# A change to a kernel

A Trainium2 kernel in Tile. Each change is traced through the code before it is run; then its result is given, and at the end why.

## The inputs

From the reference program:

~~~python
D_MODEL = 1024
BATCH = 1
SEQ = 1024
DEPTH = 2
N_META = 16
MIX_WIDTH = D_MODEL
DIFF_WIDTH = MIX_WIDTH // 2
FOX_WIDTH = MIX_WIDTH - DIFF_WIDTH
DIFF_QK_DIM = 64
DIFF_V_DIM = 2 * DIFF_QK_DIM
DIFF_HEADS = DIFF_WIDTH // DIFF_V_DIM
FOX_HEAD_DIM = 64
FOX_HEADS = FOX_WIDTH // FOX_HEAD_DIM
ROPE_THETA = 10000.0
Q_BLOCK = 128
NORM_EPS = 1e-6
SPLITS = (DIFF_HEADS * 2 * DIFF_QK_DIM, DIFF_HEADS * 2 * DIFF_QK_DIM, DIFF_WIDTH, DIFF_WIDTH,
          FOX_WIDTH, FOX_WIDTH, FOX_WIDTH, FOX_WIDTH, FOX_HEADS)
PROJ_WIDTH = sum(SPLITS)
kernel_name = 'hymba_diff_fox_hybrid'
_drawn_inputs = setup_inputs
def setup_inputs(seed: int = 0) -> dict:
    key = jax.random.key(seed)
    ks = jax.random.split(key, 14)
    f32 = jnp.float32
    x = jax.random.normal(ks[0], (BATCH, SEQ, D_MODEL), f32)
    meta_tokens = jax.random.normal(ks[1], (N_META, D_MODEL), f32)
    norm_g = 1.0 + 0.02 * jax.random.normal(ks[2], (DEPTH, D_MODEL), f32)
    w_in = jax.random.normal(ks[3], (DEPTH, D_MODEL, PROJ_WIDTH), f32) * D_MODEL ** -0.5
    b_forget = (jnp.linspace(1.0, 6.0, FOX_HEADS, dtype=f32)[None, :]
                + 0.1 * jax.random.normal(ks[4], (DEPTH, FOX_HEADS), f32))
    lam_q1 = 0.1 * jax.random.normal(ks[5], (DEPTH, DIFF_QK_DIM), f32)
    lam_k1 = 0.1 * jax.random.normal(ks[6], (DEPTH, DIFF_QK_DIM), f32)
    lam_q2 = 0.1 * jax.random.normal(ks[7], (DEPTH, DIFF_QK_DIM), f32)
    lam_k2 = 0.1 * jax.random.normal(ks[8], (DEPTH, DIFF_QK_DIM), f32)
    subln_g = 1.0 + 0.02 * jax.random.normal(ks[9], (DEPTH, DIFF_WIDTH), f32)
    w_out = jax.random.normal(ks[10], (DEPTH, MIX_WIDTH, D_MODEL), f32) * MIX_WIDTH ** -0.5
    final_g = 1.0 + 0.02 * jax.random.normal(ks[11], (D_MODEL,), f32)
    return {'x': x, 'meta_tokens': meta_tokens, 'norm_g': norm_g, 'w_in': w_in,
            'b_forget': b_forget, 'lam_q1': lam_q1, 'lam_k1': lam_k1, 'lam_q2': lam_q2,
            'lam_k2': lam_k2, 'subln_g': subln_g, 'w_out': w_out, 'final_g': final_g}
def setup_inputs(seed=0):
    import zlib
    import numpy as np
    out = dict(_drawn_inputs(seed))
    spreads = {}
    factors = {'norm_g': 2.963, 'subln_g': 6.469, 'final_g': 2.827}
    for name, (base, spread) in spreads.items():
        noise = np.random.default_rng([zlib.crc32(name.encode()), seed]).standard_normal(out[name].shape)
        drawn = base * np.exp(spread * noise) if base else spread * noise
        out[name] = __import__('jax').numpy.asarray(drawn.astype(out[name].dtype))
    for name, factor in factors.items():
        out[name] = (out[name] * factor).astype(out[name].dtype)
    return out
~~~

## The kernel

This version passes the check below. Parts that the changes do not touch are left out, as marked.

~~~python
import math
from contextlib import ExitStack
import numpy as np
import concourse.bass as bass
import concourse.tile as tile
from concourse import mybir
from concourse.masks import make_identity
from concourse.mybir import AxisListType as AX
from concourse._compat import with_exitstack
F32 = mybir.dt.float32
F32R = mybir.dt.float32r
BF16 = mybir.dt.bfloat16
I32 = mybir.dt.int32
AF = mybir.ActivationFunctionType
ALU = mybir.AluOpType
P = 128
NM = 16
SEQ = 1024
L = NM + SEQ
D = 1024
KT = D // P
NB = SEQ // P
NEG = -1.0e30
EPS = 1e-6
DEPTH = 2
ST = 4
def bcast_rows(ap, n):
    return bass.AP(tensor=ap.tensor, offset=ap.offset, ap=[[0, n]] + list(ap.ap))
@with_exitstack
def hybrid_kernel(ctx: ExitStack, tc: tile.TileContext, x, meta, norm_g, w_in, b_forget,
                  lam_q1, lam_k1, lam_q2, lam_k2, subln_g, w_out, final_g, cos_t, sin_t, out):
    nc = tc.nc
    PS = bass.MemoryType.PSUM
    x2 = x[0]
    out2 = out[0]
    const = ctx.enter_context(tc.tile_pool(name="const", bufs=1))
    wp = ctx.enter_context(tc.tile_pool(name="wp", bufs=3))
    vp = ctx.enter_context(tc.tile_pool(name="vp", bufs=2))
    stk = ctx.enter_context(tc.tile_pool(name="stk", bufs=2))
    big = ctx.enter_context(tc.tile_pool(name="big", bufs=4))
    ptp = ctx.enter_context(tc.tile_pool(name="ptp", bufs=2))
    sm = ctx.enter_context(tc.tile_pool(name="sm", bufs=6))
    dr = ctx.enter_context(tc.tile_pool(name="dr", bufs=1, space=bass.MemoryType.DRAM))
    ps_j = ctx.enter_context(tc.tile_pool(name="ps_j", bufs=2, space=PS))
    ps_s = ctx.enter_context(tc.tile_pool(name="ps_s", bufs=3, space=PS))
    ps_t = ctx.enter_context(tc.tile_pool(name="ps_t", bufs=2, space=PS))
    ps_o = ctx.enter_context(tc.tile_pool(name="ps_o", bufs=1, space=PS))
    def f32(ap):
        return ap.bitcast(F32) if ap.dtype == F32R else ap
    def dma(dst, src):
        nc.sync.dma_start(out=f32(dst), in_=f32(src))
    def pj(nm="pj"):
        return ps_j.tile([P, 512], F32, name=nm, tag="pj")
    def pss():
        return ps_s.tile([P, 512], F32, name="pss")
    def pt():
        return ps_t.tile([P, 512], F32, name="pt")
    def po():
        return ps_o.tile([P, 512], F32, name="po")
    def st(name):
        return big.tile([P, L], F32, name=name, tag="st", bufs=ST)
    def et(name):
        return big.tile([P, L], F32, name=name, tag="e", bufs=4)
    def q2t(name, dt=F32R):
        return big.tile([P, L], dt, name=name, tag="q2", bufs=2)
    ident = const.tile([P, P], F32, name="ident")
    make_identity(nc, ident)
    identb = const.tile([P, P], BF16, name="identb")
    make_identity(nc, identb)
    mask = const.tile([P, P], BF16, name="mask")
    nc.gpsimd.memset(mask, 0.0)
    nc.gpsimd.affine_select(out=mask, in_=mask, compare_op=ALU.is_ge, fill=NEG, base=0,
                            pattern=[[-1, P]], channel_multiplier=1)
    ones = const.tile([P, P], F32, name="ones")
    nc.vector.memset(ones, 1.0)
    epst = const.tile([P, 1], F32, name="epst")
    nc.vector.memset(epst, EPS)
    rawm_d = const.tile([P, 96], F32, name="rawm_d")
    nc.vector.memset(rawm_d, 0.0)
    nlam = const.tile([P, DEPTH], F32, name="nlam")
    gsc = const.tile([P, DEPTH, 4], F32, name="gsc")
    bft = const.tile([8, DEPTH], F32, name="bft")
    dma(bft, b_forget.rearrange("l h -> h l"))
    dma(gsc, subln_g.rearrange("l (h p) -> p l h", p=P))
    lamv = big.tile([P, 4, DEPTH, 64], F32, name="lamv", tag="st", bufs=ST)
    for i, v in enumerate((lam_q1, lam_k1, lam_q2, lam_k2)):
        dma(lamv[:, i], bcast_rows(v, P))
    lamp = big.tile([P, 2, DEPTH, 64], F32, name="lamp", tag="st", bufs=ST)
    nc.vector.tensor_tensor(out=lamp, in0=lamv[:, 0::2], in1=lamv[:, 1::2], op=ALU.mult)
    lams = const.tile([P, 2, DEPTH], F32, name="lams")
    nc.vector.tensor_reduce(out=lams, in_=lamp, axis=AX.X, op=ALU.add)
    nc.scalar.activation(lams, lams, AF.Exp)
    nc.vector.tensor_tensor(out=nlam, in0=lams[:, 1], in1=lams[:, 0], op=ALU.subtract)
    for l in range(DEPTH):
        li = 0.8 - 0.6 * math.exp(-0.3 * l)
        nc.vector.tensor_scalar(out=nlam[:, l:l + 1], in0=nlam[:, l:l + 1], scalar1=-li, scalar2=None, op0=ALU.add)
        nc.vector.tensor_scalar(out=gsc[:, l], in0=gsc[:, l], scalar1=0.5 * (1.0 - li), scalar2=None, op0=ALU.mult)
    XTh = const.tile([P, KT, L], F32R, name="XTh")
    XTl = const.tile([P, KT, L], F32R, name="XTl")
    h1 = dr.tile([L, D], F32, name="h1")
    ms = [dr.tile([P, L], F32, name=f"ms{j}") for j in range(8)]
    augq = dr.tile([8, 4, L], F32, name="augq")
    augk = dr.tile([8, 4, L], F32, name="augk")
    onesr = big.tile([8, L], F32R, name="onesr", tag="st", bufs=ST)
    nc.vector.tensor_copy(onesr[:, 0:512], ones[0:8, 0:1].broadcast_to([8, 512]))
    nc.vector.tensor_copy(onesr[:, 512:L], ones[0:8, 0:1].broadcast_to([8, L - 512]))
    for r in (0, 1):
        dma(augq[:, r], onesr)
        dma(augk[:, 2 + r], onesr)
    def blk(b):
        return (0, NM) if b == 0 else (NM + P * (b - 1), P)
    def rsqrt(dst, v, n, m, tmp):
        iy = dst[:n, :m].bitcast(I32)
        nc.vector.tensor_scalar(out=iy, in0=v[:n, :m].bitcast(I32), scalar1=1, scalar2=None,
                                op0=ALU.logical_shift_right)
        nc.vector.tensor_scalar(out=iy, in0=iy, scalar1=-1.0, scalar2=1597463007.0, op0=ALU.mult, op1=ALU.add)
        for _ in range(3):
            nc.vector.scalar_tensor_tensor(out=tmp[:n, :m], in0=dst[:n, :m], scalar=-0.5, in1=dst[:n, :m],
                                           op0=ALU.mult, op1=ALU.mult)
            nc.vector.tensor_tensor(out=tmp[:n, :m], in0=tmp[:n, :m], in1=v[:n, :m], op=ALU.mult)
            nc.vector.scalar_tensor_tensor(out=dst[:n, :m], in0=tmp[:n, :m], scalar=1.5, in1=dst[:n, :m],
                                           op0=ALU.add, op1=ALU.mult)
    def rms_rows(hb, n, gb, dst):
        ss = sm.tile([P, 8], F32, name="ss", tag="ss", bufs=4)
        nc.scalar.activation(dst[:n], hb[:n], AF.Square, accum_out=ss[:n, 0:1])
        nc.vector.tensor_scalar(out=ss[:n, 1:2], in0=ss[:n, 0:1], scalar1=1.0 / D, scalar2=EPS,
                                op0=ALU.mult, op1=ALU.add)
        rsqrt(ss[:, 2:3], ss[:, 1:2], n, 1, ss[:, 3:4])
        nc.vector.scalar_tensor_tensor(out=dst[:n], in0=hb[:n], scalar=ss[:n, 2:3], in1=gb[:n],
                                       op0=ALU.mult, op1=ALU.mult)
    def build_u(b, hb, gb):
        t0, n = blk(b)
        u = st("u")
        rms_rows(hb, n, gb, u[:, :D])
        for a in range(2):
            ps = pt()
            psv = ps[:, :4 * n].rearrange("p (k t) -> p k t", k=4)
            for k in range(4):
                nc.tensor.transpose(psv[:, k], u[:n, (4 * a + k) * P:(4 * a + k + 1) * P], ident[:n, :n])
            hv = XTh[:, 4 * a:4 * a + 4, t0:t0 + n]
            nc.scalar.copy(hv, psv)
            nc.vector.tensor_tensor(out=XTl[:, 4 * a:4 * a + 4, t0:t0 + n], in0=psv,
                                    in1=hv.bitcast(F32), op=ALU.subtract)
    def load_w(l, col):
        his, los = [], []
        for hf in range(2):
            raw = wp.tile([P, 4, P], F32, name="wraw", tag="wraw", bufs=2)
            dma(raw, w_in[l, 512 * hf:512 * hf + 512, col:col + P].rearrange("(k p) c -> p k c", p=P))
            for qt in range(2):
                r = raw[:, 2 * qt:2 * qt + 2]
                hi = wp.tile([P, 2, P], F32R, name="whi", tag="whi", bufs=6)
                nc.gpsimd.tensor_scalar(out=hi, in0=r, scalar1=1.0, scalar2=1.0, op0=ALU.mult, op1=ALU.mult)
                lo = wp.tile([P, 2, P], F32R, name="wlo", tag="wlo", bufs=6)
                nc.gpsimd.tensor_tensor(out=lo, in0=r, in1=hi.bitcast(F32), op=ALU.subtract)
                his.append(hi)
                los.append(lo)
        return his, los
    CH_ALL = [(0, 348), (348, 346), (694, 346)]
    CH_REAL = [(NM, 512), (NM + 512, 512)]
    CH_BLK = [(0, NM + 2 * P), (NM + 2 * P, 3 * P), (NM + 5 * P, 3 * P)]
    def proj(l, col, chunks, evac):
        his, los = load_w(l, col)
        for t0, n in chunks:
            ps = pj(f"pj_{l}_{col}")
            cnt = 0
            for k in range(KT):
                hi, lo = his[k // 2][:, k % 2, :], los[k // 2][:, k % 2, :]
                for w, xx in ((hi, XTh), (lo, XTh), (hi, XTl)):
                    nc.tensor.matmul(ps[:, :n], lhsT=w, rhs=xx[:, k, t0:t0 + n],
                                     start=(cnt == 0), stop=(cnt == 23))
                    cnt += 1
            evac(ps, t0, n)
            yield 24 * n / 2370.0
    def forget(l):
        raw = wp.tile([P, KT, 8], F32, name="wf", tag="wraw", bufs=2)
        dma(raw, w_in[l, :, 4096:4104].rearrange("(k p) c -> p k c", p=P))
        A, B = [], []
        for qt in range(4):
            a = wp.tile([P, 2, P], F32R, name="wfa", tag="whi", bufs=6)
            b = wp.tile([P, 2, P], F32R, name="wfb", tag="wlo", bufs=6)
# ... lines 181 to 190 left out
        for t0, n in CH_ALL:
# ... lines 192 to 202 left out
        X, E = xl[0:8], e[0:8]
# ... lines 204 to 206 left out
        nc.scalar.activation(E, E, AF.Exp, scale=-1.0)
# ... lines 208 to 211 left out
        nc.scalar.activation(t, ln, AF.Exp, scale=-1.0)
# ... lines 213 to 232 left out
    def unit_cols(j):
        base = (128 * j) if j < 4 else (2048 + 128 * (j - 4))
        return base, base + 512, base + 1024, base + 1536
    def unit_proj(l, j, U, tabs):
        diff = j < 4
        cq, ck, cv, _ = unit_cols(j)
        tq = 0 if l == 0 else NM
        ch_q = CH_ALL if l == 0 else CH_REAL
        U.diff, U.j, U.l, U.tq = diff, j, l, tq
        lowhalf, tophalf = slice(0, 64), slice(64, 128)
        halves = (lowhalf, tophalf)
        def project(col, chunks, t_lo, scale, split):
            if not diff:
                def ev(ps, t0, n):
                    split(ps, 0, scale, t0, n)
                yield from proj(l, col, chunks, ev)
                return
            raw = st("raw")
            def ev(ps, t0, n):
                nc.scalar.activation(raw[:, t0:t0 + n], ps[:, :n], AF.Copy, scale=scale)
            yield from proj(l, col, chunks, ev)
            sw = st("sw")
            for a, b in ((0, 32), (32, 0), (64, 96), (96, 64)):
                dma(sw[a:a + 32, t_lo:], raw[b:b + 32, t_lo:])
            nc.vector.tensor_tensor(out=raw[:, t_lo:], in0=raw[:, t_lo:], in1=tabs[0][:, t_lo:], op=ALU.mult)
            nc.gpsimd.tensor_tensor(out=sw[:, t_lo:], in0=sw[:, t_lo:], in1=tabs[1][:, t_lo:], op=ALU.mult)
            nc.vector.tensor_tensor(out=raw[:, t_lo:], in0=raw[:, t_lo:], in1=sw[:, t_lo:], op=ALU.add)
            split(raw, t_lo, 1.0, t_lo, L - t_lo)
        def sub(dst, src, scale, hi):
            if scale == 1.0:
                nc.vector.tensor_tensor(out=dst, in0=src, in1=hi.bitcast(F32), op=ALU.subtract)
            else:
                nc.vector.scalar_tensor_tensor(out=dst, in0=src, scalar=scale, in1=hi.bitcast(F32),
                                               op0=ALU.mult, op1=ALU.subtract)
        def hi_part(dst, src, scale):
            if scale == 1.0:
                nc.scalar.copy(dst, src)
            else:
                nc.scalar.activation(dst, src, AF.Copy, scale=scale)
        U.K1 = [stk.tile([P, L], F32R, name=f"k{m}") for m in range(2)]
        def split_k(src, c0, scale, t0, n):
            for m in range(2):
                x = src[halves[m], c0:c0 + n]
                hi = U.K1[m][halves[m], t0:t0 + n]
                hi_part(hi, x, scale)
                sub(U.K1[m][halves[1 - m], t0:t0 + n], x, scale, hi)
        yield from project(ck, CH_ALL, 0, 1.0, split_k)
        U.Qa = [stk.tile([P, L], F32R, name=f"qa{m}") for m in range(2)]
        if diff:
            ql = stk.tile([P, L], F32R, name="ql", tag="ql")
            U.Qb = [ql[halves[m]] for m in range(2)]
            U.Kb = [U.K1[m][halves[m]] for m in range(2)]
            lo_at = halves
        else:
            k2 = [stk.tile([P, L], F32R, name="k2a", tag="ql"), q2t("k2b")]
            q2 = [st("q2").bitcast(F32R) for m in range(2)]
            for m in range(2):
                dma(k2[m][0:64], U.K1[m][halves[m]])
                dma(k2[m][64:68], augk[2 * (j - 4) + m])
                dma(q2[m][64:68, tq:], augq[2 * (j - 4) + m, :, tq:])
            U.Qb = [q2[m][0:68] for m in range(2)]
            U.Kb = [k2[m][0:68] for m in range(2)]
            lo_at = (lowhalf, lowhalf)
        def split_q(src, c0, scale, t0, n):
            for m in range(2):
                x = src[halves[m], c0:c0 + n]
                hi = U.Qa[m][halves[m], t0:t0 + n]
                hi_part(hi, x, scale)
                sub((ql if diff else q2[m])[lo_at[m], t0:t0 + n], x, scale, hi)
        yield from project(cq, ch_q, tq, 0.125, split_q)
        for m in range(2):
            dma(U.Qa[m][halves[1 - m], tq:], U.Qa[m][halves[m], tq:])
        V = vp.tile([P, NB, 2, P], F32R, name="V")
        V4 = V.rearrange("p b a (c d) -> p b (a c) d", d=64)
        Vm = vp.tile([96, 2, P], F32R, name="Vm")
        def evv(ps, t0, n):
            vr = big.tile([P, 512], F32, name="vr", tag="ck", bufs=2)
            nc.scalar.activation(vr[:, :n], ps[:, :n], AF.Copy, scale=1.0 if diff else 0.5)
            tok = t0
            if t0 == 0:
                rm3 = rawm_d.rearrange("p (r c) -> p r c", r=3)
                for r in ((0, 1, 2) if diff else (0, 1)):
                    nc.vector.tensor_copy(rm3[:, r, 0:NM], vr[:, 0:NM])
                ps = pj("vt")
                nc.tensor.transpose(ps[0:96, 0:P], rawm_d, ident)
                if diff:
                    nc.scalar.copy(Vm[:, 0, :], ps[0:96, 0:P])
                    nc.vector.tensor_tensor(out=Vm[32:64, 0, :], in0=ps[32:64, 0:P],
                                            in1=Vm[32:64, 0, :].bitcast(F32), op=ALU.subtract)
                else:
                    Vm4 = Vm.rearrange("p a (c d) -> p (a c) d", d=64)
                    src = ps[0:96, 0:P].rearrange("p (m d) -> p m d", m=2)
                    nc.scalar.copy(Vm4[:, 0::3, :], src)
                    nc.vector.tensor_tensor(out=Vm4[:, 1:3, :], in0=src, in1=Vm4[:, 0::3, :].bitcast(F32),
                                            op=ALU.subtract)
                tok = NM
            b0 = (tok - NM) // P
            nb = (t0 + n - tok) // P
            ps = pj("vt")
            for b in range(nb):
                o = tok + b * P - t0
                nc.tensor.transpose(ps[:, b * P:(b + 1) * P], vr[:, o:o + P], ident)
            if diff:
                hv, lv = V[:, b0:b0 + nb, 0, :], V[:, b0:b0 + nb, 1, :]
                src = ps[:, :nb * P].rearrange("p (b d) -> p b d", d=P)
            else:
                hv, lv = V4[:, b0:b0 + nb, 0::3, :], V4[:, b0:b0 + nb, 1:3, :]
                src = ps[:, :nb * P].rearrange("p (b m d) -> p b m d", m=2, d=64)
            nc.scalar.copy(hv, src)
            nc.vector.tensor_tensor(out=lv, in0=src, in1=hv.bitcast(F32), op=ALU.subtract)
        yield from proj(l, cv, CH_BLK, evv)
        U.V, U.Vm = V, Vm
    def unit_gate(l, U, from_dram):
        tq = U.tq
        cz = unit_cols(U.j)[3]
        if from_dram:
            OT = big.tile([P, L], F32, name="otl", tag="ot", bufs=2)
            dma(OT[:, tq:], ms[U.j][:, tq:])
        else:
            OT = U.OT
        def evz(ps, t0, n):
            gt = big.tile([P, 512], F32, name="gt", tag="ck", bufs=2)
            nc.scalar.activation(gt[:, :n], ps[:, :n], AF.Tanh, scale=0.5)
            nc.vector.scalar_tensor_tensor(out=gt[:, :n], in0=gt[:, :n], scalar=1.0,
                                           in1=ps[:, :n], op0=ALU.add, op1=ALU.mult)
            nc.vector.tensor_tensor(out=OT[:, t0:t0 + n], in0=OT[:, t0:t0 + n], in1=gt[:, :n], op=ALU.mult)
        yield from proj(l, cz, CH_ALL if l == 0 else CH_REAL, evz)
        dma(ms[U.j][:, tq:], OT[:, tq:])
    def scores(U, m, i):
        t = NM + P * i
        W = NM + P * (i + 1)
# ... lines 364 to 367 left out
        else:
            chs = [(0, 348), (348, 346), (694, 346)]
        s = sm.tile([P, 8], F32, name="sst", tag="sst", bufs=8)
        E = et("E")
        pts = []
        for c, (c0, n) in enumerate(chs):
            ps = pss()
            nn = max(n, 256)
            nc.tensor.matmul(ps[:, :nn], lhsT=U.Qa[m][:, t:t + P], rhs=U.K1[m][:, c0:c0 + nn],
                             start=True, stop=False)
            last = c == len(chs) - 1
            nc.tensor.matmul(ps[:, :nn], lhsT=U.Qb[m][:, t:t + P], rhs=U.Kb[m][:, c0:c0 + nn],
                             start=False, stop=not last)
            if last:
                nc.tensor.matmul(ps[:, n - P:n], lhsT=identb, rhs=mask, start=False, stop=True)
            nc.vector.tensor_reduce(out=s[:, c:c + 1], in_=ps[:, :n], axis=AX.X, op=ALU.max, negate=True)
            pts.append((ps, c0, n))
        nch = len(chs)
        if nch > 1:
            nc.vector.tensor_reduce(out=s[:, 0:1], in_=s[:, 0:nch], axis=AX.X, op=ALU.min)
        for c, (ps, c0, n) in enumerate(pts):
            nc.scalar.activation(E[:, c0:c0 + n], ps[:, :n], AF.Exp, bias=s[:, 0:1], accum_out=s[:, 4 + c:5 + c])
        if nch > 1:
            nc.vector.tensor_reduce(out=s[:, 4:5], in_=s[:, 4:4 + nch], axis=AX.X, op=ALU.add)
        nc.vector.reciprocal(out=s[:, 7:8], in_=s[:, 4:5])
        return E, s[:, 7:8], W
    def probs(U, hd, i):
        if U.diff:
            E1, r1, W = scores(U, 0, i)
            E2, r2, _ = scores(U, 1, i)
            nc.vector.tensor_tensor(out=r2, in0=r2, in1=nlam[:, U.l:U.l + 1], op=ALU.mult)
            nc.gpsimd.tensor_scalar(out=E2[:, :W], in0=E2[:, :W], scalar1=r2, scalar2=1.0, op0=ALU.mult, op1=ALU.mult)
            nc.vector.scalar_tensor_tensor(out=E1[:, :W], in0=E1[:, :W], scalar=r1, in1=E2[:, :W],
                                           op0=ALU.mult, op1=ALU.add)
            return E1
        E, r, W = scores(U, hd, i)
        nc.gpsimd.tensor_scalar(out=E[:, :W], in0=E[:, :W], scalar1=r, scalar2=1.0, op0=ALU.mult, op1=ALU.mult)
        return E
    def finish_o(U, hd, ps, t0, n):
        OT = U.OT
        if U.diff:
            nc.scalar.copy(OT[:, t0:t0 + n], ps[:, :n])
            sq = ptp.tile([P, 256], F32, name="sq", tag="pm")
# ... lines 411 to 419 left out
        else:
            a = 64 * hd
            b = 64 - a
            tmp = ptp.tile([P, 256], F32, name="otmp", tag="pm")
            nc.scalar.copy(tmp[a:a + 64, :n], ps[b:b + 64, :n])
            nc.vector.tensor_tensor(out=OT[a:a + 64, t0:t0 + n], in0=ps[a:a + 64, :n], in1=tmp[a:a + 64, :n],
                                    op=ALU.add)
    def split_pt(ps, hi, lo):
        nc.scalar.copy(hi, ps)
        nc.vector.tensor_tensor(out=lo, in0=ps, in1=hi.bitcast(F32), op=ALU.subtract)
    def pv_meta(U, hd, o, pm, n, first, last):
        kk = 96 if U.diff else 64
        nc.tensor.matmul(o[:, :n], lhsT=U.Vm[0:kk, hd, :], rhs=pm[0:kk, :n], start=first, stop=last)
    def split_meta(U, ps, n):
        pm = ptp.tile([96, 256], F32R, name="pm")
        nc.scalar.copy(pm[0:32, :n], ps[0:32, :n])
        b = 32
        if U.diff:
            nc.scalar.copy(pm[32:64, :n], ps[0:32, :n])
            b = 64
        nc.vector.tensor_tensor(out=pm[b:b + 32, :n], in0=ps[0:32, :n], in1=pm[0:32, :n].bitcast(F32),
                                op=ALU.subtract)
        return pm
    def pv(U, hd, o, kb, hi, lo, last):
        if U.diff:
            nc.tensor.matmul(o[:, :256], lhsT=U.V[:, kb, 0, :], rhs=hi, start=False, stop=False)
            nc.tensor.matmul(o[:, :256], lhsT=U.V[:, kb, 1, :], rhs=hi, start=False, stop=False)
            nc.tensor.matmul(o[:, :256], lhsT=U.V[:, kb, 0, :], rhs=lo, start=False, stop=last)
        else:
            nc.tensor.matmul(o[:, :256], lhsT=U.V[:, kb, hd, :], rhs=hi, start=False, stop=False)
            nc.tensor.matmul(o[:, :256], lhsT=U.V[:, kb, hd, :], rhs=lo, start=False, stop=last)
    def attend_meta(U):
        s = sm.tile([P, 8], F32, name="sst", tag="sst", bufs=8)
        pm2 = sm.tile([16, 2, 32], F32, name="pm2", tag="pm2", bufs=2)
        nc.vector.memset(pm2, 0.0)
        for m in range(2):
            ps = pss()
            nc.tensor.matmul(ps[:, 0:NM], lhsT=U.Qa[m][:, 0:P], rhs=U.K1[m][:, 0:NM], start=True, stop=False)
            nc.tensor.matmul(ps[:, 0:NM], lhsT=U.Qb[m][:, 0:P], rhs=U.Kb[m][:, 0:NM], start=False, stop=False)
            nc.tensor.matmul(ps[:, 0:NM], lhsT=identb, rhs=mask[:, 0:NM], start=False, stop=True)
            nc.vector.tensor_reduce(out=s[0:16, m:m + 1], in_=ps[0:16, 0:NM], axis=AX.X, op=ALU.max, negate=True)
            nc.scalar.activation(pm2[:, m, 0:16], ps[0:16, 0:NM], AF.Exp, bias=s[0:16, m:m + 1],
                                 accum_out=s[0:16, 2 + m:3 + m])
        nc.vector.reciprocal(out=s[0:16, 4:6], in_=s[0:16, 2:4])
        if U.diff:
            nc.vector.tensor_tensor(out=s[0:16, 5:6], in0=s[0:16, 5:6], in1=nlam[0:16, U.l:U.l + 1], op=ALU.mult)
        for m in range(2):
            nc.vector.tensor_scalar(out=pm2[:, m, 0:16], in0=pm2[:, m, 0:16], scalar1=s[0:16, 4 + m:5 + m],
                                    scalar2=None, op0=ALU.mult)
        if U.diff:
            nc.vector.tensor_tensor(out=pm2[:, 0, 0:16], in0=pm2[:, 0, 0:16], in1=pm2[:, 1, 0:16], op=ALU.add)
        for hd in range(1 if U.diff else 2):
            ps = pt()
            nc.tensor.transpose(ps[0:32, 0:16], pm2[:, hd], ident[0:16, 0:16])
            pm = split_meta(U, ps, 16)
            o = po()
            pv_meta(U, hd, o, pm, 16, True, True)
            finish_o(U, hd, o, 0, 16)
    def attend(U, park):
        U.OT = big.tile([P, L], F32, name="OT", tag="ot", bufs=2)
        if U.diff:
            U.vr = sm.tile([P, 3, 12], F32, name="vr_", tag="subn", bufs=2)
# ... lines 482 to 485 left out
        for c in range(4):
            for hd in range(nh):
# ... lines 488 to 497 left out
                for g in range(c):
# ... lines 499 to 503 left out
                    hi = ptp.tile([P, 512], F32R, name="pth", bufs=3)
                    lo = ptp.tile([P, 512], F32R, name="ptl", bufs=2)
# ... lines 506 to 515 left out
                hi = ptp.tile([P, 512], F32R, name="pth", bufs=3)
                lo = ptp.tile([P, 512], F32R, name="ptl", bufs=2)
# ... lines 518 to 526 left out
        tq = U.tq
        OT = U.OT
# ... lines 529 to 549 left out
    def drain(g):
        for _ in g:
            pass
    def weave(ga, gb, ta, tb):
        a = b = 0.0
        da = db = False
        while not (da and db):
# ... lines 557 to 561 left out
            else:
                try:
                    b += next(gb)
                except StopIteration:
                    db = True
    gb = st("gb")[:, :D]
    dma(gb, bcast_rows(norm_g[0], P))
    for b in range(NB + 1):
        t0, n = blk(b)
        hb = et("hb")[:, :D]
        dma(hb[:n], meta if b == 0 else x2[P * (b - 1):P * b])
        build_u(b, hb, gb)
    for l in range(DEPTH):
        tabs = (q2t("cos", F32), q2t("sin", F32))
        dma(tabs[0], cos_t)
        dma(tabs[1], sin_t)
        units = [Unit() for _ in range(8)]
        drain(unit_proj(l, 0, units[0], tabs))
        drain(forget(l))
        for j in range(8):
# ... lines 582 to 586 left out
            else:
                drain(attend(units[j], False))
                for jj in range(4, 8):
                    drain(unit_gate(l, units[jj], jj < 7))
        tq = 0 if l == 0 else NM
        for j in range(8):
            mt = st("mt")
            dma(mt[:, tq:], ms[j][:, tq:])
            nc.scalar.copy(XTh[:, j, tq:], mt[:, tq:])
            nc.vector.tensor_tensor(out=XTl[:, j, tq:], in0=mt[:, tq:], in1=XTh[:, j, tq:].bitcast(F32),
                                    op=ALU.subtract)
        slots = [(t, stk) for t in ("k0", "k1", "qa0", "qa1", "ql") for _ in range(2)] + [("q2", big)] * 2 + [("e", big)] * 4
        nb_ = {"e": 4}
        wo = []
        si = 0
        for k in range(KT):
            raw = st("wor")
            dma(raw[:, :D], w_out[l, P * k:P * k + P, :])
            pair = []
            for _ in range(2):
                tg, pl = slots[si]
                si += 1
                pair.append(pl.tile([P, L], F32R, name=f"wo_{tg}", tag=tg, bufs=nb_.get(tg, 2)))
            nc.scalar.copy(pair[0][:, :D], raw[:, :D])
            nc.gpsimd.tensor_tensor(out=pair[1][:, :D], in0=raw[:, :D], in1=pair[0][:, :D].bitcast(F32), op=ALU.subtract)
            wo.append(pair)
        gb = st("gb")[:, :D]
        dma(gb, bcast_rows(norm_g[l + 1] if l + 1 < DEPTH else final_g, P))
        blocks = list(range(NB + 1)) if l == 0 else list(range(1, NB + 1))
        for b in blocks:
            t0, n = blk(b)
            hb = st("hb")[:, :D]
            if l == 0:
                dma(hb[:n], meta if b == 0 else x2[P * (b - 1):P * b])
            else:
                dma(hb[:n], h1[t0:t0 + n])
            m0 = t0
            for hf in range(2):
                ps = pj() if hf == 0 else pss()
                cnt = 0
                for k in range(KT):
                    for w, xx in ((0, XTh), (1, XTh), (0, XTl)):
                        nc.tensor.matmul(ps, lhsT=xx[:, k, m0:m0 + P], rhs=wo[k][w][:, 512 * hf:512 * hf + 512],
                                         start=(cnt == 0), stop=(cnt == 23))
                        cnt += 1
                nc.vector.tensor_tensor(out=hb[:n, 512 * hf:512 * hf + 512], in0=ps[:n],
                                        in1=hb[:n, 512 * hf:512 * hf + 512], op=ALU.add)
            if l == 0:
                if b > 0:
                    dma(h1[t0:t0 + n], hb[:n])
                build_u(b, hb, gb)
            else:
                o = st("fo")[:, :D]
                rms_rows(hb, n, gb, o)
                dma(out2[P * (b - 1):P * b], o)
_INS = ['x', 'meta_tokens', 'norm_g', 'w_in', 'b_forget', 'lam_q1', 'lam_k1', 'lam_q2', 'lam_k2',
        'subln_g', 'w_out', 'final_g']
_OUTS = [((1, SEQ, D), 'float32')]
def rope_tables():
    half = 32
    inv = (np.float32(10000.0) ** (-np.arange(half, dtype=np.float32) / np.float32(half))).astype(np.float32)
    ang = (np.arange(L, dtype=np.float32)[:, None] * inv[None, :]).astype(np.float32).astype(np.float64)
    cos = np.cos(ang).astype(np.float32).T
    sin = np.sin(ang).astype(np.float32).T
    return (np.ascontiguousarray(np.concatenate([cos, cos, cos, cos])),
            np.ascontiguousarray(np.concatenate([-sin, sin, -sin, sin])))
def kernel(**inputs):
# ... lines 654 to 660 left out
    for name, a in named:
        arrays[f"in_{name}_dram"] = a
        args.append(nc.dram_tensor(f"in_{name}_dram", a.shape, mybir.dt.from_np(a.dtype), kind="ExternalInput").ap())
    for i, (shape, dtype) in enumerate(_OUTS):
        dt = mybir.dt.from_np(np.dtype(dtype))
        args.append(nc.dram_tensor(f"out_{i}_dram", shape, dt, kind="ExternalOutput").ap())
# ... lines 667 to 671 left out
~~~

## The check

Each version is built for the chip and then run in the instruction-level simulator with its race detector on. The run must end, and the outputs must be finite and agree with the reference within bounds. A version can fail by a data race, a semaphore race, a deadlock, NaN or inf, wrong values, a read of memory that it has not written, or a refusal by the build. The simulator fills memory that was never written with NaN and refuses most reads of bytes that still belong to an earlier tile. Tile gives a tile its slot at its first write; tiles of one tag take their slots in the order in which the code first writes them, while other ready work may be reordered; a deadlock over slots is found when the kernel is built. The race detector takes semaphore waits and drains, with what follows from them, as order. Queue order serves between TensorE's matmuls and transposes, except in the row-tile case below; on another engine it does not order a compute instruction's write after an earlier compute instruction's read, whatever the distance. It also counts as data races, when nothing orders them, two engines on one PSUM bank and 32-partition quadrant, reads included; two matmuls from different row tiles of one tiling mode into one bank and quadrant; and two Pool instructions in which different Q7 cores both read or both write the same 16 partitions, the cores being counted from each operand's start partition. A wait on an engine's compute instruction covers its earlier compute instructions. Most reads of SBUF or PSUM bytes last written under another tensor's name are refused, padding included.

## Change 1, to the kernel above

~~~diff
--- before.py
+++ after.py
@@ -65,48 +65,45 @@
         return big.tile([P, L], dt, name=name, tag="q2", bufs=2)
     ident = const.tile([P, P], F32, name="ident")
     make_identity(nc, ident)
-    identb = const.tile([P, P], BF16, name="identb")
-    make_identity(nc, identb)
-    mask = const.tile([P, P], BF16, name="mask")
+    mask = const.tile([P, 4 * P], BF16, name="mask")
     nc.gpsimd.memset(mask, 0.0)
-    nc.gpsimd.affine_select(out=mask, in_=mask, compare_op=ALU.is_ge, fill=NEG, base=0,
-                            pattern=[[-1, P]], channel_multiplier=1)
+    nc.gpsimd.affine_select(out=mask, in_=mask, compare_op=ALU.is_ge, fill=NEG, base=3 * P,
+                            pattern=[[-1, 4 * P]], channel_multiplier=1)
     ones = const.tile([P, P], F32, name="ones")
     nc.vector.memset(ones, 1.0)
-    epst = const.tile([P, 1], F32, name="epst")
-    nc.vector.memset(epst, EPS)
     rawm_d = const.tile([P, 96], F32, name="rawm_d")
     nc.vector.memset(rawm_d, 0.0)
-    nlam = const.tile([P, DEPTH], F32, name="nlam")
-    gsc = const.tile([P, DEPTH, 4], F32, name="gsc")
-    bft = const.tile([8, DEPTH], F32, name="bft")
-    dma(bft, b_forget.rearrange("l h -> h l"))
-    dma(gsc, subln_g.rearrange("l (h p) -> p l h", p=P))
-    lamv = big.tile([P, 4, DEPTH, 64], F32, name="lamv", tag="st", bufs=ST)
-    for i, v in enumerate((lam_q1, lam_k1, lam_q2, lam_k2)):
-        dma(lamv[:, i], bcast_rows(v, P))
-    lamp = big.tile([P, 2, DEPTH, 64], F32, name="lamp", tag="st", bufs=ST)
-    nc.vector.tensor_tensor(out=lamp, in0=lamv[:, 0::2], in1=lamv[:, 1::2], op=ALU.mult)
-    lams = const.tile([P, 2, DEPTH], F32, name="lams")
-    nc.vector.tensor_reduce(out=lams, in_=lamp, axis=AX.X, op=ALU.add)
-    nc.scalar.activation(lams, lams, AF.Exp)
-    nc.vector.tensor_tensor(out=nlam, in0=lams[:, 1], in1=lams[:, 0], op=ALU.subtract)
-    for l in range(DEPTH):
-        li = 0.8 - 0.6 * math.exp(-0.3 * l)
-        nc.vector.tensor_scalar(out=nlam[:, l:l + 1], in0=nlam[:, l:l + 1], scalar1=-li, scalar2=None, op0=ALU.add)
-        nc.vector.tensor_scalar(out=gsc[:, l], in0=gsc[:, l], scalar1=0.5 * (1.0 - li), scalar2=None, op0=ALU.mult)
     XTh = const.tile([P, KT, L], F32R, name="XTh")
     XTl = const.tile([P, KT, L], F32R, name="XTl")
     h1 = dr.tile([L, D], F32, name="h1")
     ms = [dr.tile([P, L], F32, name=f"ms{j}") for j in range(8)]
     augq = dr.tile([8, 4, L], F32, name="augq")
     augk = dr.tile([8, 4, L], F32, name="augk")
-    onesr = big.tile([8, L], F32R, name="onesr", tag="st", bufs=ST)
-    nc.vector.tensor_copy(onesr[:, 0:512], ones[0:8, 0:1].broadcast_to([8, 512]))
-    nc.vector.tensor_copy(onesr[:, 512:L], ones[0:8, 0:1].broadcast_to([8, L - 512]))
-    for r in (0, 1):
-        dma(augq[:, r], onesr)
-        dma(augk[:, 2 + r], onesr)
+    nlam = const.tile([P, DEPTH], F32, name="nlam")
+    gsc = const.tile([P, DEPTH, 4], F32, name="gsc")
+    bft = const.tile([8, DEPTH], F32, name="bft")
+    lams = const.tile([P, 2, DEPTH], F32, name="lams")
+    def setup_scalars():
+        dma(bft, b_forget.rearrange("l h -> h l"))
+        dma(gsc, subln_g.rearrange("l (h p) -> p l h", p=P))
+        lamv = big.tile([P, 4, DEPTH, 64], F32, name="lamv", tag="st", bufs=ST)
+        for i, v in enumerate((lam_q1, lam_k1, lam_q2, lam_k2)):
+            dma(lamv[:, i], bcast_rows(v, P))
+        lamp = big.tile([P, 2, DEPTH, 64], F32, name="lamp", tag="st", bufs=ST)
+        nc.vector.tensor_tensor(out=lamp, in0=lamv[:, 0::2], in1=lamv[:, 1::2], op=ALU.mult)
+        nc.vector.tensor_reduce(out=lams, in_=lamp, axis=AX.X, op=ALU.add)
+        nc.scalar.activation(lams, lams, AF.Exp)
+        nc.vector.tensor_tensor(out=nlam, in0=lams[:, 1], in1=lams[:, 0], op=ALU.subtract)
+        for l in range(DEPTH):
+            li = 0.8 - 0.6 * math.exp(-0.3 * l)
+            nc.vector.tensor_scalar(out=nlam[:, l:l + 1], in0=nlam[:, l:l + 1], scalar1=-li, scalar2=None, op0=ALU.add)
+            nc.vector.tensor_scalar(out=gsc[:, l], in0=gsc[:, l], scalar1=0.5 * (1.0 - li), scalar2=None, op0=ALU.mult)
+        onesr = big.tile([8, L], F32R, name="onesr", tag="st", bufs=ST)
+        nc.vector.tensor_copy(onesr[:, 0:512], ones[0:8, 0:1].broadcast_to([8, 512]))
+        nc.vector.tensor_copy(onesr[:, 512:L], ones[0:8, 0:1].broadcast_to([8, L - 512]))
+        for r in (0, 1):
+            dma(augq[:, r], onesr)
+            dma(augk[:, 2 + r], onesr)
     def blk(b):
         return (0, NM) if b == 0 else (NM + P * (b - 1), P)
     def rsqrt(dst, v, n, m, tmp):
@@ -120,18 +117,27 @@
             nc.vector.tensor_tensor(out=tmp[:n, :m], in0=tmp[:n, :m], in1=v[:n, :m], op=ALU.mult)
             nc.vector.scalar_tensor_tensor(out=dst[:n, :m], in0=tmp[:n, :m], scalar=1.5, in1=dst[:n, :m],
                                            op0=ALU.add, op1=ALU.mult)
-    def rms_rows(hb, n, gb, dst):
-        ss = sm.tile([P, 8], F32, name="ss", tag="ss", bufs=4)
-        nc.scalar.activation(dst[:n], hb[:n], AF.Square, accum_out=ss[:n, 0:1])
-        nc.vector.tensor_scalar(out=ss[:n, 1:2], in0=ss[:n, 0:1], scalar1=1.0 / D, scalar2=EPS,
+    def rms_stats(hbs, junk):
+        ss = sm.tile([P, 4, 4], F32, name="ss", tag="ss", bufs=2)
+        m = len(hbs)
+        rows = max(n for _, n in hbs)
+        if any(n < rows for _, n in hbs):
+            nc.vector.memset(ss[:, 0], 1.0)
+        for c, (hb, n) in enumerate(hbs):
+            nc.scalar.activation(junk[c][:n], hb[:n], AF.Square, accum_out=ss[:n, 0, c:c + 1])
+        nc.vector.tensor_scalar(out=ss[:rows, 1, :m], in0=ss[:rows, 0, :m], scalar1=1.0 / D, scalar2=EPS,
                                 op0=ALU.mult, op1=ALU.add)
-        rsqrt(ss[:, 2:3], ss[:, 1:2], n, 1, ss[:, 3:4])
-        nc.vector.scalar_tensor_tensor(out=dst[:n], in0=hb[:n], scalar=ss[:n, 2:3], in1=gb[:n],
-                                       op0=ALU.mult, op1=ALU.mult)
-    def build_u(b, hb, gb):
+        rsqrt(ss[:, 2], ss[:, 1], rows, m, ss[:, 3])
+        return [ss[:, 2, c:c + 1] for c in range(m)]
+    def rms_apply(hb, n, r, gb, dst, on_pool=False):
+        if on_pool:
+            nc.scalar.mul(dst[:n], hb[:n], r[:n])
+            nc.gpsimd.tensor_tensor(out=dst[:n], in0=dst[:n], in1=gb[:n], op=ALU.mult)
+        else:
+            nc.vector.scalar_tensor_tensor(out=dst[:n], in0=hb[:n], scalar=r[:n], in1=gb[:n],
+                                           op0=ALU.mult, op1=ALU.mult)
+    def put_ut(b, u):
         t0, n = blk(b)
-        u = st("u")
-        rms_rows(hb, n, gb, u[:, :D])
         for a in range(2):
             ps = pt()
             psv = ps[:, :4 * n].rearrange("p (k t) -> p k t", k=4)
@@ -158,6 +164,10 @@
     CH_ALL = [(0, 348), (348, 346), (694, 346)]
     CH_REAL = [(NM, 512), (NM + 512, 512)]
     CH_BLK = [(0, NM + 2 * P), (NM + 2 * P, 3 * P), (NM + 5 * P, 3 * P)]
+    late = []
+    def run_late():
+        while late:
+            late.pop(0)()
     def proj(l, col, chunks, evac):
         his, los = load_w(l, col)
         for t0, n in chunks:
@@ -169,6 +179,7 @@
                     nc.tensor.matmul(ps[:, :n], lhsT=w, rhs=xx[:, k, t0:t0 + n],
                                      start=(cnt == 0), stop=(cnt == 23))
                     cnt += 1
+            run_late()
             evac(ps, t0, n)
             yield 24 * n / 2370.0
     def forget(l):
@@ -277,37 +288,14 @@
                 hi_part(hi, x, scale)
                 sub(U.K1[m][halves[1 - m], t0:t0 + n], x, scale, hi)
         yield from project(ck, CH_ALL, 0, 1.0, split_k)
-        U.Qa = [stk.tile([P, L], F32R, name=f"qa{m}") for m in range(2)]
-        if diff:
-            ql = stk.tile([P, L], F32R, name="ql", tag="ql")
-            U.Qb = [ql[halves[m]] for m in range(2)]
-            U.Kb = [U.K1[m][halves[m]] for m in range(2)]
-            lo_at = halves
-        else:
-            k2 = [stk.tile([P, L], F32R, name="k2a", tag="ql"), q2t("k2b")]
-            q2 = [st("q2").bitcast(F32R) for m in range(2)]
-            for m in range(2):
-                dma(k2[m][0:64], U.K1[m][halves[m]])
-                dma(k2[m][64:68], augk[2 * (j - 4) + m])
-                dma(q2[m][64:68, tq:], augq[2 * (j - 4) + m, :, tq:])
-            U.Qb = [q2[m][0:68] for m in range(2)]
-            U.Kb = [k2[m][0:68] for m in range(2)]
-            lo_at = (lowhalf, lowhalf)
-        def split_q(src, c0, scale, t0, n):
-            for m in range(2):
-                x = src[halves[m], c0:c0 + n]
-                hi = U.Qa[m][halves[m], t0:t0 + n]
-                hi_part(hi, x, scale)
-                sub((ql if diff else q2[m])[lo_at[m], t0:t0 + n], x, scale, hi)
-        yield from project(cq, ch_q, tq, 0.125, split_q)
-        for m in range(2):
-            dma(U.Qa[m][halves[1 - m], tq:], U.Qa[m][halves[m], tq:])
         V = vp.tile([P, NB, 2, P], F32R, name="V")
         V4 = V.rearrange("p b a (c d) -> p b (a c) d", d=64)
         Vm = vp.tile([96, 2, P], F32R, name="Vm")
         def evv(ps, t0, n):
             vr = big.tile([P, 512], F32, name="vr", tag="ck", bufs=2)
             nc.scalar.activation(vr[:, :n], ps[:, :n], AF.Copy, scale=1.0 if diff else 0.5)
+            late.append(lambda: transpose_v(vr, t0, n))
+        def transpose_v(vr, t0, n):
             tok = t0
             if t0 == 0:
                 rm3 = rawm_d.rearrange("p (r c) -> p r c", r=3)
@@ -342,6 +330,31 @@
             nc.vector.tensor_tensor(out=lv, in0=src, in1=hv.bitcast(F32), op=ALU.subtract)
         yield from proj(l, cv, CH_BLK, evv)
         U.V, U.Vm = V, Vm
+        U.Qa = [stk.tile([P, L], F32R, name=f"qa{m}") for m in range(2)]
+        if diff:
+            ql = stk.tile([P, L], F32R, name="ql", tag="ql")
+            U.Qb = [ql[halves[m]] for m in range(2)]
+            U.Kb = [U.K1[m][halves[m]] for m in range(2)]
+            lo_at = halves
+        else:
+            k2 = [stk.tile([P, L], F32R, name="k2a", tag="ql"), q2t("k2b")]
+            q2 = [st("q2").bitcast(F32R) for m in range(2)]
+            for m in range(2):
+                dma(k2[m][0:64], U.K1[m][halves[m]])
+                dma(k2[m][64:68], augk[2 * (j - 4) + m])
+                dma(q2[m][64:68, tq:], augq[2 * (j - 4) + m, :, tq:])
+            U.Qb = [q2[m][0:68] for m in range(2)]
+            U.Kb = [k2[m][0:68] for m in range(2)]
+            lo_at = (lowhalf, lowhalf)
+        def split_q(src, c0, scale, t0, n):
+            for m in range(2):
+                x = src[halves[m], c0:c0 + n]
+                hi = U.Qa[m][halves[m], t0:t0 + n]
+                hi_part(hi, x, scale)
+                sub((ql if diff else q2[m])[lo_at[m], t0:t0 + n], x, scale, hi)
+        yield from project(cq, ch_q, tq, 0.125, split_q)
+        for m in range(2):
+            dma(U.Qa[m][halves[1 - m], tq:], U.Qa[m][halves[m], tq:])
     def unit_gate(l, U, from_dram):
         tq = U.tq
         cz = unit_cols(U.j)[3]
@@ -369,24 +382,32 @@
             chs = [(0, 348), (348, 346), (694, 346)]
         s = sm.tile([P, 8], F32, name="sst", tag="sst", bufs=8)
         E = et("E")
+        nch = len(chs)
         pts = []
         for c, (c0, n) in enumerate(chs):
             ps = pss()
             nn = max(n, 256)
             nc.tensor.matmul(ps[:, :nn], lhsT=U.Qa[m][:, t:t + P], rhs=U.K1[m][:, c0:c0 + nn],
                              start=True, stop=False)
-            last = c == len(chs) - 1
             nc.tensor.matmul(ps[:, :nn], lhsT=U.Qb[m][:, t:t + P], rhs=U.Kb[m][:, c0:c0 + nn],
-                             start=False, stop=not last)
-            if last:
-                nc.tensor.matmul(ps[:, n - P:n], lhsT=identb, rhs=mask, start=False, stop=True)
-            nc.vector.tensor_reduce(out=s[:, c:c + 1], in_=ps[:, :n], axis=AX.X, op=ALU.max, negate=True)
-            pts.append((ps, c0, n))
-        nch = len(chs)
-        if nch > 1:
-            nc.vector.tensor_reduce(out=s[:, 0:1], in_=s[:, 0:nch], axis=AX.X, op=ALU.min)
-        for c, (ps, c0, n) in enumerate(pts):
-            nc.scalar.activation(E[:, c0:c0 + n], ps[:, :n], AF.Exp, bias=s[:, 0:1], accum_out=s[:, 4 + c:5 + c])
+                             start=False, stop=True)
+            if c == nch - 1:
+                nc.vector.tensor_tensor_reduce(out=E[:, c0:c0 + n], in0=ps[:, :n], in1=mask[:, 4 * P - n:],
+                                               scale=1.0, scalar=NEG, op0=ALU.add, op1=ALU.max,
+                                               accum_out=s[:, c:c + 1])
+                pts.append((E[:, c0:c0 + n], c0, n))
+            else:
+                nc.vector.tensor_reduce(out=s[:, c:c + 1], in_=ps[:, :n], axis=AX.X, op=ALU.max, negate=True)
+                pts.append((ps[:, :n], c0, n))
+        if nch == 1:
+            nc.vector.tensor_scalar(out=s[:, 3:4], in0=s[:, 0:1], scalar1=-1.0, scalar2=None, op0=ALU.mult)
+        else:
+            if nch == 3:
+                nc.vector.tensor_tensor(out=s[:, 0:1], in0=s[:, 0:1], in1=s[:, 1:2], op=ALU.min)
+            nc.vector.scalar_tensor_tensor(out=s[:, 3:4], in0=s[:, nch - 1:nch], scalar=-1.0, in1=s[:, 0:1],
+                                           op0=ALU.mult, op1=ALU.min)
+        for c, (src, c0, n) in enumerate(pts):
+            nc.scalar.activation(E[:, c0:c0 + n], src, AF.Exp, bias=s[:, 3:4], accum_out=s[:, 4 + c:5 + c])
         if nch > 1:
             nc.vector.tensor_reduce(out=s[:, 4:5], in_=s[:, 4:4 + nch], axis=AX.X, op=ALU.add)
         nc.vector.reciprocal(out=s[:, 7:8], in_=s[:, 4:5])
@@ -450,16 +471,16 @@
             nc.tensor.matmul(o[:, :256], lhsT=U.V[:, kb, hd, :], rhs=lo, start=False, stop=last)
     def attend_meta(U):
         s = sm.tile([P, 8], F32, name="sst", tag="sst", bufs=8)
-        pm2 = sm.tile([16, 2, 32], F32, name="pm2", tag="pm2", bufs=2)
+        pm2 = sm.tile([16, 2, 32], F32, name="pm2", tag="pm2", bufs=1)
         nc.vector.memset(pm2, 0.0)
         for m in range(2):
             ps = pss()
             nc.tensor.matmul(ps[:, 0:NM], lhsT=U.Qa[m][:, 0:P], rhs=U.K1[m][:, 0:NM], start=True, stop=False)
-            nc.tensor.matmul(ps[:, 0:NM], lhsT=U.Qb[m][:, 0:P], rhs=U.Kb[m][:, 0:NM], start=False, stop=False)
-            nc.tensor.matmul(ps[:, 0:NM], lhsT=identb, rhs=mask[:, 0:NM], start=False, stop=True)
-            nc.vector.tensor_reduce(out=s[0:16, m:m + 1], in_=ps[0:16, 0:NM], axis=AX.X, op=ALU.max, negate=True)
-            nc.scalar.activation(pm2[:, m, 0:16], ps[0:16, 0:NM], AF.Exp, bias=s[0:16, m:m + 1],
-                                 accum_out=s[0:16, 2 + m:3 + m])
+            nc.tensor.matmul(ps[:, 0:NM], lhsT=U.Qb[m][:, 0:P], rhs=U.Kb[m][:, 0:NM], start=False, stop=True)
+            e = pm2[:, m, 0:16]
+            nc.vector.tensor_tensor(out=e, in0=ps[0:16, 0:NM], in1=mask[0:16, 3 * P:3 * P + NM], op=ALU.add)
+            nc.vector.tensor_reduce(out=s[0:16, m:m + 1], in_=e, axis=AX.X, op=ALU.max, negate=True)
+            nc.scalar.activation(e, e, AF.Exp, bias=s[0:16, m:m + 1], accum_out=s[0:16, 2 + m:3 + m])
         nc.vector.reciprocal(out=s[0:16, 4:6], in_=s[0:16, 2:4])
         if U.diff:
             nc.vector.tensor_tensor(out=s[0:16, 5:6], in0=s[0:16, 5:6], in1=nlam[0:16, U.l:U.l + 1], op=ALU.mult)
@@ -564,13 +585,23 @@
                     b += next(gb)
                 except StopIteration:
                     db = True
-    gb = st("gb")[:, :D]
-    dma(gb, bcast_rows(norm_g[0], P))
+    hbs = []
+    gb = None
     for b in range(NB + 1):
         t0, n = blk(b)
-        hb = et("hb")[:, :D]
+        hb = (et if b % 2 else st)("hb")[:, :D]
         dma(hb[:n], meta if b == 0 else x2[P * (b - 1):P * b])
-        build_u(b, hb, gb)
+        hbs.append((hb, n))
+        if b == 1:
+            gb = big.tile([P, L], F32, name="gb", tag="ot", bufs=2)[:, :D]
+            dma(gb, bcast_rows(norm_g[0], P))
+    for grp in ((0, 1), (2, 3), (4, 5), (6, 7, 8)):
+        us = [stk.tile([P, L], F32, name="u", tag=("k0", "k1", "qa0", "qa1")[b % 4])[:, :D] for b in grp]
+        rs = rms_stats([hbs[b] for b in grp], us)
+        for b, u, r in zip(grp, us, rs):
+            rms_apply(*hbs[b], r, gb, u, on_pool=b in (3, 5, 7))
+            put_ut(b, u)
+    setup_scalars()
     for l in range(DEPTH):
         tabs = (q2t("cos", F32), q2t("sin", F32))
         dma(tabs[0], cos_t)
@@ -588,57 +619,79 @@
                 drain(attend(units[j], False))
                 for jj in range(4, 8):
                     drain(unit_gate(l, units[jj], jj < 7))
+        run_late()
         tq = 0 if l == 0 else NM
+        slots = [(t, stk) for _ in range(2) for t in ("k0", "k1", "qa0", "qa1", "ql")] + [("ot", big)] * 2 + [("e", big)] * 4
+        nb_ = {"e": 4}
+        wo = []
+        for k in range(KT):
+            pair = []
+            for i in range(2):
+                tg, pl = slots[2 * k + i]
+                pair.append(pl.tile([P, L], F32R, name=f"wo_{tg}", tag=tg, bufs=nb_.get(tg, 2)))
+            for hf in range(2):
+                c = slice(512 * hf, 512 * hf + 512)
+                raw = wp.tile([P, 512], F32, name="wor", tag="wraw", bufs=2)
+                dma(raw, w_out[l, P * k:P * k + P, c])
+                nc.scalar.copy(pair[0][:, c], raw)
+                (nc.gpsimd if k % 2 else nc.vector).tensor_tensor(out=pair[1][:, c], in0=raw,
+                                                                  in1=pair[0][:, c].bitcast(F32), op=ALU.subtract)
+            wo.append(pair)
         for j in range(8):
-            mt = st("mt")
-            dma(mt[:, tq:], ms[j][:, tq:])
+            if j < 7:
+                mt = st("mt")
+                dma(mt[:, tq:], ms[j][:, tq:])
+            else:
+                mt = units[7].OT
             nc.scalar.copy(XTh[:, j, tq:], mt[:, tq:])
             nc.vector.tensor_tensor(out=XTl[:, j, tq:], in0=mt[:, tq:], in1=XTh[:, j, tq:].bitcast(F32),
                                     op=ALU.subtract)
-        slots = [(t, stk) for t in ("k0", "k1", "qa0", "qa1", "ql") for _ in range(2)] + [("q2", big)] * 2 + [("e", big)] * 4
-        nb_ = {"e": 4}
-        wo = []
-        si = 0
-        for k in range(KT):
-            raw = st("wor")
-            dma(raw[:, :D], w_out[l, P * k:P * k + P, :])
-            pair = []
-            for _ in range(2):
-                tg, pl = slots[si]
-                si += 1
-                pair.append(pl.tile([P, L], F32R, name=f"wo_{tg}", tag=tg, bufs=nb_.get(tg, 2)))
-            nc.scalar.copy(pair[0][:, :D], raw[:, :D])
-            nc.gpsimd.tensor_tensor(out=pair[1][:, :D], in0=raw[:, :D], in1=pair[0][:, :D].bitcast(F32), op=ALU.subtract)
-            wo.append(pair)
         gb = st("gb")[:, :D]
         dma(gb, bcast_rows(norm_g[l + 1] if l + 1 < DEPTH else final_g, P))
-        blocks = list(range(NB + 1)) if l == 0 else list(range(1, NB + 1))
-        for b in blocks:
+        def out_mm(ps, b, hf, k):
+            m0 = blk(b)[0]
+            for i, (w, xx) in enumerate(((0, XTh), (1, XTh), (0, XTl))):
+                nc.tensor.matmul(ps, lhsT=xx[:, k, m0:m0 + P], rhs=wo[k][w][:, 512 * hf:512 * hf + 512],
+                                 start=(k == 0 and i == 0), stop=(k == KT - 1 and i == 2))
+        def out_tail(b, pss_):
             t0, n = blk(b)
             hb = st("hb")[:, :D]
             if l == 0:
                 dma(hb[:n], meta if b == 0 else x2[P * (b - 1):P * b])
             else:
                 dma(hb[:n], h1[t0:t0 + n])
-            m0 = t0
             for hf in range(2):
-                ps = pj() if hf == 0 else pss()
-                cnt = 0
+                c = slice(512 * hf, 512 * hf + 512)
+                nc.vector.tensor_tensor(out=hb[:n, c], in0=pss_[hf][:n], in1=hb[:n, c], op=ALU.add)
+            if l == 0 and b > 0:
+                dma(h1[t0:t0 + n], hb[:n])
+            u = st("u")[:, :D]
+            r, = rms_stats([(hb, n)], [u])
+            rms_apply(hb, n, r, gb, u)
+            if l == 0:
+                return lambda: put_ut(b, u)
+            dma(out2[P * (b - 1):P * b], u)
+            return lambda: None
+        blocks = list(range(NB + 1)) if l == 0 else list(range(1, NB + 1))
+        first, rest = blocks[:3], blocks[3:]
+        acc = {}
+        for b, mk in zip(first, ((pj, pj), (pss, pss), (pss, po))):
+            acc[b] = [mk[0](), mk[1]()]
+        for k in range(KT):
+            for b in first:
+                for hf in range(2):
+                    out_mm(acc[b][hf], b, hf, k)
+        todo = [out_tail(b, acc[b]) for b in first]
+        for b in rest:
+            ps2 = [pj(), pss()]
+            for hf in range(2):
                 for k in range(KT):
-                    for w, xx in ((0, XTh), (1, XTh), (0, XTl)):
-                        nc.tensor.matmul(ps, lhsT=xx[:, k, m0:m0 + P], rhs=wo[k][w][:, 512 * hf:512 * hf + 512],
-                                         start=(cnt == 0), stop=(cnt == 23))
-                        cnt += 1
-                nc.vector.tensor_tensor(out=hb[:n, 512 * hf:512 * hf + 512], in0=ps[:n],
-                                        in1=hb[:n, 512 * hf:512 * hf + 512], op=ALU.add)
-            if l == 0:
-                if b > 0:
-                    dma(h1[t0:t0 + n], hb[:n])
-                build_u(b, hb, gb)
-            else:
-                o = st("fo")[:, :D]
-                rms_rows(hb, n, gb, o)
-                dma(out2[P * (b - 1):P * b], o)
+                    out_mm(ps2[hf], b, hf, k)
+            for f in todo:
+                f()
+            todo = [out_tail(b, ps2)]
+        for f in todo:
+            f()
 _INS = ['x', 'meta_tokens', 'norm_g', 'w_in', 'b_forget', 'lam_q1', 'lam_k1', 'lam_q2', 'lam_k2',
         'subln_g', 'w_out', 'final_g']
 _OUTS = [((1, SEQ, D), 'float32')]
~~~

### Trace

1. The diff in order.
   - Constants: `identb` and `epst` go; `mask` grows to [P, 512] bf16 with `base=3 * P`.
   - Scalar setup moves into `setup_scalars()`, called after the first norm; it uses tag `st`.
   - `rms_rows`/`build_u` become `rms_stats` (`ss` [P,4,4], 2 bufs), `rms_apply` (a Pool branch) and `put_ut`.
   - `late` and `run_late()` delay the V transposes by one projection chunk; they use `ps_j` and tag `ck`.
   - `unit_proj`: V now precedes Q.
   - `scores` and `attend_meta`: the mask is added on VectorE; `pm2` drops to 1 buf.
   - First norm: nine `hb` over tags `e` and `st`, `u` in `stk` tags, `gb` in tag `ot`.
   - Output phase: `wo` slots use `ot` instead of `q2`, `wor` uses tag `wraw`, unit 7 skips DRAM, three blocks interleave over six banks, and `put_ut` is deferred.

2. Mask geometry. The kept condition is 384 + p - j >= 0. In `mask[:, 4 * P - n:]`, column c is j = 512 - n + c, so it is kept when c <= p + n - 128. For n=144 row 0 keeps c <= 16: the 16 meta tokens plus itself. For n=346, row 127 keeps all 346. In `attend_meta`, `mask[0:16, 3 * P:3 * P + NM]` keeps c <= p. Both are causal. The chunk lists for small W are partly left out; a chunk fits one bank, so n <= 512 and the slice start is not negative.

3. Softmax signs. The last chunk gives `accum_out` = +max (start value NEG); the others give -max through `negate=True`. nch=1: `s[:, 3:4]` = -s0. nch=2: min(-s1, s0). nch=3: s0 = min(s0, s1), then min(-s2, s0). Each is minus the row maximum. Sums take columns 4..6 and the reciprocal column 7, so column 3 is free. The last chunk's Exp reads and writes `E[:, c0:c0+n]`, which `tensor_tensor_reduce` has just written; masked entries near -1e30 become 0. That operation has one PSUM input and one SBUF input, within the Trainium skill's limit of one PSUM tensor input per VectorE instruction.

4. `attend_meta`: `e` is first zeroed, then written by the add, reduced, and exponentiated in place. Columns 16..31 stay zero for the transpose. With one buffer, the next `pm2` waits for the two transposes, which depend on nothing later. Closed.

5. `rms_stats` group (0,1): counts are 16 and 128, so rows=128, and `nc.vector.memset(ss[:, 0], 1.0)` fills rows 16..127 of column 0 before they are read. Groups (2,3), (4,5) and (6,7,8) have equal counts, so all read columns are written. `rsqrt` slices `[:n, :m]` from 2-D views `ss[:, 2]`, `ss[:, 1]`, `ss[:, 3]`. In `out_tail` at b=0, rows=16 and only 16 rows are read.

6. Pool branch for b=3, 5, 7: a ScalarE multiply by a [P,1] pointer, then a Pool multiply of SBUF operands all starting at partition 0. Each core stays on its own partitions.

7. Start-up slots. Odd blocks 1,3,5,7 fill the four `e` slots. Even blocks 0,2,4,6,8 are five tiles for four `st` slots. Can hb8 lock? It waits for hb0, released by block 0's apply, which needs hb0, hb1 (shared `ss`), `gb`, u0 and u1; all their DMAs stand ahead of hb8's. `u` for b=8 is a third `k0` tile and waits for u0, freed by `put_ut(0)`. Forward only. `lamv`, `lamp` and `onesr` then follow in `st`. `nlam`, `gsc`, `bft`, `augq` and `augk` are written before the layer loop reads them.

8. Late transposes. V chunk 0 pushes late0; chunk 1's matmuls run, then `run_late()`, then its evacuation pushes late1; chunk 2 handles late1; Q's first chunk handles late2, so V is complete before `unit_proj` ends. The lambda captures `evv`'s own arguments. `ps_j` has two slots: the projection holds one, late0 needs two `vt` tiles. The second can use the first `vt`'s slot, whose readers do not depend on the projection's evacuation; that evacuation is also independent of `vt`. `ck` holds one old `vr`, drained before the next `vr` or `gt` is written. No cycle.

9. Q after V: `split_q` and the closures still see `ql`, `q2`, `lo_at` before use. `st` order is K's raw/sw, then Q's. Both Qa halves are filled as previously, from tq.

10. `wo` slots: ten `stk`, two `ot`, four `e`, total 16 for 8 pairs. Pair k=5 takes both `ot` slots while `units[7].OT` is read later in code by `mt = units[7].OT`. Does that lock? The second `ot` tile waits for j=7's copy and subtraction. Those write XTh/XTl column block 7, whose earlier readers are the gate matmuls, and need no `wraw` slot, no `st` slot and no `wo` tile. The blocked write and the `wraw` tiles behind it hold nothing these need, so as other ready work they go ahead. OT has been gated by the jj=7 call, which takes `U.OT`, so its values are what `ms[7]` would hold, from tq on.

11. Output banks: block 1 of the first three takes two pj, the next two pss, the third pss and po: six separate banks (2+3+1). Six open groups each start at k=0, i=0 in their own bank, so no `first_mm` clears another's bits.

12. `st` in layer 0's tails: `gb`, u0, u1, hb2 fill four slots and u2 needs a fifth while hb2 lives. u0 is freed by `put_ut(0)`, coded after block 3's matmuls. Block 3 needs acc[0]'s pj, freed by tail 0, and a pss freed by tail 1; neither needs u2. `put_ut(0)` then needs pt slots and XTh columns 0..15, whose readers are finished. So u0 frees, u2 proceeds, with hb3 after it. No cycle.

13. XTh overwriting: block 0 reads columns 0..127 before any `put_ut`. Block b reads its own 128 columns before its `put_ut(b)`; block 8 ends at 1040. Old data is read everywhere it should be. Layer 1's `put_ut` is replaced by the out DMA.

14. Space, per partition in bytes. XTh+XTl 66560, stk 41600, big 49920+4096, wp 16384, vp 18432, ptp 12288: 209280. Small constants and sm with 32-byte padding were about 2080+1216, so 212576. The change is mask +768, identb -256, epst -32, pm2 -256, ss 64x2 against 32x4 = 0: +224, about 212800 against about 208 KiB. Any further tiles in left-out lines of forget, attend and finish_o cannot be added; the printed total fits with a thin margin. Whether a left-out line still names `identb` or `epst` is also unseen; every printed use is gone.

15. Weighing: no fault follows from the printed lines. The riskiest access is `mt = units[7].OT` against the `ot` slots of `wo`, closed by the independence of j=7's copy in step 10; next come the u2 slot of step 12 and the thin space margin of step 14. The forecast is that the version passes.

Verdict before the run: it passes the check (chance of passing: 77 in 100).

### Result

The version passed the check.

## Why change 1 passed

A near version read memory that it had not written, or went out of bounds:

~~~text
RuntimeError: Attempt to read data for sbuf tensor V_606 (id: 73) accessed memory that's uninitialized
~~~

From that version to this one:

~~~diff
--- before.py
+++ after.py
@@ -289,29 +289,4 @@
                 sub(U.K1[m][halves[1 - m], t0:t0 + n], x, scale, hi)
         yield from project(ck, CH_ALL, 0, 1.0, split_k)
-        U.Qa = [stk.tile([P, L], F32R, name=f"qa{m}") for m in range(2)]
-        if diff:
-            ql = stk.tile([P, L], F32R, name="ql", tag="ql")
-            U.Qb = [ql[halves[m]] for m in range(2)]
-            U.Kb = [U.K1[m][halves[m]] for m in range(2)]
-            lo_at = halves
-        else:
-            k2 = [stk.tile([P, L], F32R, name="k2a", tag="ql"), q2t("k2b")]
-            q2 = [st("q2").bitcast(F32R) for m in range(2)]
-            for m in range(2):
-                dma(k2[m][0:64], U.K1[m][halves[m]])
-                dma(k2[m][64:68], augk[2 * (j - 4) + m])
-                dma(q2[m][64:68, tq:], augq[2 * (j - 4) + m, :, tq:])
-            U.Qb = [q2[m][0:68] for m in range(2)]
-            U.Kb = [k2[m][0:68] for m in range(2)]
-            lo_at = (lowhalf, lowhalf)
-        def split_q(src, c0, scale, t0, n):
-            for m in range(2):
-                x = src[halves[m], c0:c0 + n]
-                hi = U.Qa[m][halves[m], t0:t0 + n]
-                hi_part(hi, x, scale)
-                sub((ql if diff else q2[m])[lo_at[m], t0:t0 + n], x, scale, hi)
-        yield from project(cq, ch_q, tq, 0.125, split_q)
-        for m in range(2):
-            dma(U.Qa[m][halves[1 - m], tq:], U.Qa[m][halves[m], tq:])
         V = vp.tile([P, NB, 2, P], F32R, name="V")
         V4 = V.rearrange("p b a (c d) -> p b (a c) d", d=64)
@@ -356,4 +331,29 @@
         yield from proj(l, cv, CH_BLK, evv)
         U.V, U.Vm = V, Vm
+        U.Qa = [stk.tile([P, L], F32R, name=f"qa{m}") for m in range(2)]
+        if diff:
+            ql = stk.tile([P, L], F32R, name="ql", tag="ql")
+            U.Qb = [ql[halves[m]] for m in range(2)]
+            U.Kb = [U.K1[m][halves[m]] for m in range(2)]
+            lo_at = halves
+        else:
+            k2 = [stk.tile([P, L], F32R, name="k2a", tag="ql"), q2t("k2b")]
+            q2 = [st("q2").bitcast(F32R) for m in range(2)]
+            for m in range(2):
+                dma(k2[m][0:64], U.K1[m][halves[m]])
+                dma(k2[m][64:68], augk[2 * (j - 4) + m])
+                dma(q2[m][64:68, tq:], augq[2 * (j - 4) + m, :, tq:])
+            U.Qb = [q2[m][0:68] for m in range(2)]
+            U.Kb = [k2[m][0:68] for m in range(2)]
+            lo_at = (lowhalf, lowhalf)
+        def split_q(src, c0, scale, t0, n):
+            for m in range(2):
+                x = src[halves[m], c0:c0 + n]
+                hi = U.Qa[m][halves[m], t0:t0 + n]
+                hi_part(hi, x, scale)
+                sub((ql if diff else q2[m])[lo_at[m], t0:t0 + n], x, scale, hi)
+        yield from project(cq, ch_q, tq, 0.125, split_q)
+        for m in range(2):
+            dma(U.Qa[m][halves[1 - m], tq:], U.Qa[m][halves[m], tq:])
     def unit_gate(l, U, from_dram):
         tq = U.tq
~~~

The likeliest break is the delayed V transpose. `evv` now only copies the chunk to `vr` and pushes `transpose_v`; the writes of `V` are coded later, when some `proj` reaches `run_late()`. The third V chunk starts at NM + 5·128 = 656, so it fills blocks 5 to 7, and no V chunk follows to pop it.

In this version `yield from project(cq, ch_q, tq, 0.125, split_q)` stands after the V projection. Its first chunk calls `run_late()`, so every write of `V` is coded before `unit_proj` ends and `attend` can read `U.V`.

The near version differs only in having the Q code before V. There the last closure stays in `late` until a later unit's projection or a gate. At `drain(attend(units[j], False))`, with `unit_gate` only afterwards, reads of blocks 5 to 7 come ahead of their writes, and no dependency on a write not yet coded can exist. That fits "tensor V_606 … uninitialized" in substance: the message names `V_606` only. Which unit and matmul it was is not printed; blocks 5 to 7 are likely. The deciding rule comes from the code, where a read needs its writer coded earlier, and the message confirms it.

On a chip. No chip run of this version is shown, and a pass in the simulator leaves that open.

The trace in hindsight. Step 8 decided it: it follows late0, late1 and late2 and ends with "Q's first chunk handles late2, so V is complete before `unit_proj` ends", exactly what the near version lacks. Step 15 ranked `units[7].OT`, the u2 slot and the space margin as riskiest and left this place out; the near run points to step 8.

Step 4 is false in one count: "waits for the two transposes". `range(1 if U.diff else 2)` gives one for a diff unit, two for a fox unit; its conclusion stands.

The build and run settle the doubts of steps 10 and 12 (no slot deadlock) and step 14 (the space fits, and no left-out line needs `identb` or `epst`). Steps 2 and 14 leaned partly on left-out lines.

To carry over. When a change defers writes to a list that the next projection drains, find for the last deferred entry which later call pops it, and check that this call is coded before the first reader of the tile.
